# A change to a kernel

A Trainium2 kernel in raw Bass. Each change is traced through the code before it is run; then its result is given, and at the end why.

## The inputs

From the reference program:

~~~python
D_MODEL = 1024
BATCH = 1
SEQ = 128
DEPTH = 2
DEC_BATCH = 1
DEC_SEQ = 512
PAST_LEN = 128
GRID_W = 64
ATTN_WIDTH = 512
N_HEADS = 8
N_KV_HEADS = 2
HEAD_DIM = 64
GQA = N_HEADS // N_KV_HEADS
ROPE_THETA = 10000.0
ROT_PAIRS = HEAD_DIM // 4
Q_BLOCK = 128
SSM_WIDTH = 512
SSM_HEADS = 8
SSM_HEAD_DIM = 64
SSM_GROUPS = 2
SSM_STATE = 64
CONV_W = 5
CHUNK = 128
N_EXPERTS = 16
EC_FACTOR = 2
EXPERT_FF = 1024
EPS = 1e-6
MIX_WIDTH = ATTN_WIDTH + SSM_WIDTH
Q_DIM = N_HEADS * HEAD_DIM
KV_DIM = N_KV_HEADS * HEAD_DIM
BC_DIM = SSM_GROUPS * SSM_STATE
CONV_DIM = SSM_WIDTH + 2 * BC_DIM
IN_DIM = Q_DIM + 2 * KV_DIM + CONV_DIM + SSM_WIDTH + 2 * SSM_HEADS
SPLITS = (Q_DIM, Q_DIM + KV_DIM, Q_DIM + 2 * KV_DIM, Q_DIM + 2 * KV_DIM + CONV_DIM,
          Q_DIM + 2 * KV_DIM + CONV_DIM + SSM_WIDTH)
kernel_name = "hybrid_attn_ssd_ec_diffusion_step"
~~~

The reference program's inputs, by name, type and shape:

~~~text
x_prompt: float32 [1, 128, 1024]
x_sample: float32 [1, 512, 1024]
cache_k: float32 [1, 2, 128, 2, 64]
cache_v: float32 [1, 2, 128, 2, 64]
state_ssm: float32 [1, 2, 2, 8, 64, 64]
c: float32 [1, 1024]
c_ctx: float32 [1024]
norm1: float32 [2, 1024]
norm2: float32 [2, 1024]
ada_w: float32 [2, 1024, 6144]
ada_b: float32 [2, 6144]
w_in: float32 [2, 1024, 2064]
conv_w: float32 [2, 5, 768]
conv_b: float32 [2, 768]
q_norm: float32 [2, 64]
k_norm: float32 [2, 64]
A_log: float32 [2, 2, 8]
dt_bias: float32 [2, 2, 8]
d_skip: float32 [2, 8]
ssm_norm: float32 [2, 512]
w_out: float32 [2, 1024, 1024]
w_router: float32 [2, 1024, 16]
w_gate: float32 [2, 16, 1024, 1024]
w_up: float32 [2, 16, 1024, 1024]
w_down: float32 [2, 16, 1024, 1024]
~~~

## The kernel

This version passes the check below. Parts that the changes do not touch are left out, as marked.

~~~python
from contextlib import ExitStack
import numpy as np
import concourse.bass as bass
from concourse import mybir
F32 = mybir.dt.float32
F32R = mybir.dt.float32r
I32 = mybir.dt.int32
U32 = mybir.dt.uint32
ALU = mybir.AluOpType
ACT = mybir.ActivationFunctionType
AX = mybir.AxisListType
P = 128
D = 1024
KD = D // P
LAYERS = 2
CTX, LAT = 128, 512
TOK = CTX + LAT
NT = TOK // P
HD = 64
HEADS, KVH = 8, 2
GQ = HEADS // KVH
UN = 1 + GQ * LAT // P
XBC = 768
NC_ = XBC // P
# ... lines 25 to 31 left out
GRP = 32
CROW = 32
PAD = 3 * GRP
MAIN = 768
REST = 256
# ... lines 37 to 39 left out
R_ADAB, R_N1, R_N2, R_SN, R_CB, R_CW, R_C, VROWS = 0, 48, 56, 64, 68, 74, 104, 120
B_QN, B_KN, B_AL, B_DTB, B_SK, BCOLS = 0, 64, 128, 144, 160, 168
SETS = ((0, 0, CTX), (1, CTX, LAT))
CW = 132
CL = CW + LAT
XL = CL + 4
def conv_cols(t):
    a = 0 if t == 0 else CW + (t - 1) * P
    return slice(a, a + P)
def build(nc, x_prompt, x_sample, cache_k, cache_v, state, vrows, bparams, rope, ada_first, ada_rest, w_in, w_out,
          w_router, w_exp, x_res, new_k, new_v, new_h):
    ctx = ExitStack()
    with ctx:
        def sb(name, shape, dt=F32):
            return ctx.enter_context(nc.sbuf_tensor(name, shape, dt))
        xn_dram = nc.dram_tensor("normed_rows", (TOK, D), F32, kind="Internal").ap()
        arena = sb("arena", [P, KD * IN_DIM + KD * D])
        RA = sb("RA", [P, NT * D])
# ... lines 58 to 63 left out
        vp = sb("vp", [P, VROWS])
        bp = sb("bp", [P, BCOLS])
        mod = sb("mod", [P, 48, 2])
        amp1 = sb("amp1", [P, KD, 2])
# ... lines 68 to 102 left out
        RC = tb("RC", [P, NT * D])
        RD = tb("RD", [P, NT * 256])
        RE = tb("RE", [P, NC_ * XL])
        RF = tb("RF", [P, NC_ * CL])
# ... lines 107 to 109 left out
        ada1 = sb("ada1", [P, KD, 2 * D])
        PS = ctx.enter_context(nc.psum_tensor("PS", [P, 8 * 512], F32))
        def bank(b, n=512):
            return PS[:, b * 512:b * 512 + n]
        x_t = RA[:, :].rearrange("p (t d) -> p t d", t=NT)
        cat = x_t
# ... lines 116 to 120 left out
        xin = RE[:, :].rearrange("p (c s) -> p c s", c=NC_)
# ... lines 122 to 125 left out
        g1b = RE[:, 0:2 * D].rearrange("p (s d) -> p s d", s=2)
        junk = RE[:, 2 * D:3 * D]
        optmp = RF[:, 0:D]
        mrows = RF[:, 2520:3032]
# ... lines 130 to 150 left out
        xg = RA[0:SLOT, 0:D]
        ys = RA[0:SLOT, D:2 * D]
        hid = RA[:, 2 * D:2 * D + MAIN]
        g2r = RA[0:SLOT, 3 * D:4 * D]
        g2x = RA[96:P, 3 * D:3 * D + 2 * REST].rearrange("p (s c) -> p s c", s=2)
        wa = RE[0:CROW + EXP, 0:LAT]
        wb = RE[0:CROW + EXP, LAT:2 * LAT]
        topv = RE[0:CROW + EXP, 2 * LAT:2 * LAT + CAP_L]
# ... lines 159 to 167 left out
            def at(self, l, n):
                return l * (self.per * self.unit) + (n * self.unit + self.one)
        class Chain:
# ... lines 171 to 175 left out
            def link(self, ins):
                self.n += 1
                ins.then_inc(self.sem, 1)
                self.eng.wait_ge(self.sem, self.rnd * self.per + self.n)
# ... lines 180 to 199 left out
        ada_used = Signal("ada_used", 1)
        ada2_used = Signal("ada2_used", KD)
        rows0 = Signal("rows0", 1)
        rows_act = Signal("rows_act", 1)
        rows_dve = Signal("rows_dve", 1)
        mod_ps = Signal("mod_ps", 1)
# ... lines 206 to 210 left out
        mod_rdy = Signal("mod_rdy", 1)
        ss_rdy = Signal("ss_rdy", 15)
        u_rdy = Signal("u_rdy", 15)
        rstd_rdy = Signal("rstd_rdy", 15)
        xn_rdy = Signal("xn_rdy", 15)
# ... lines 216 to 220 left out
        pads = Signal("pads", 1)
# ... lines 222 to 326 left out
        def _(sp):
# ... lines 328 to 350 left out
            for l in range(LAYERS):
# ... lines 352 to 380 left out
                if l == 0:
                    sp.dma_start(x_res[0:CTX, :], x_prompt).then_inc(x_copied, 16)
                    sp.dma_start(x_res[CTX:TOK, :], x_sample).then_inc(x_copied, 16)
# ... lines 384 to 388 left out
                                 w_exp[bass.ds(E, 1), j * P:(j + 1) * P, :].rearrange("a p n -> (a p) n")
                                 ).then_inc(ew_in[j].sem, 16)
                def gate_up_parts(E):
                    for j in range(4):
                        sp.wait_ge(gu_used.sem, 4 * E + (j - 3))
                        expert_part(E, j)
                def down_parts(E):
                    for j in range(2):
                        sp.wait_ge(dn_used.sem, 2 * E + j)
                        expert_part(E, 4 + j)
                for j in range(6):
                    if j == 0:
                        sp.wait_ge(ip_ps.sem, ip_ps.at(l, 27))
                    elif j == 1:
                        sp.wait_ge(o_ps.sem, o_ps.at(l, GQ + 1))
                    elif j == 4:
                        sp.wait_ge(op_ps.sem, op_ps.at(l, NT))
                    expert_part(l * EXP, j)
                gate_up_parts(l * EXP + 1)
                with sp.Fori(1, EXP - 1) as e:
                    gate_up_parts(l * EXP + e + 1)
                    down_parts(l * EXP + e)
                if l + 1 < LAYERS:
                    sp.wait_ge(stored.sem, stored.at(l, 2 * NT))
                    sp.wait_ge(col_rdy.sem, col_rdy.at(l, 1))
                    vectors(l + 1)
                    first_modulation(l + 1)
                    caches(l + 1)
                down_parts(l * EXP + EXP - 1)
            sp.wait_ge(x_copied, 32)
            sp.wait_ge(stored.sem, stored.at(LAYERS, 0))
            sp.wait_ge(kv_out.sem, kv_out.at(LAYERS, 0))
            sp.wait_ge(h_out.sem, h_out.at(LAYERS, 0))
            sp.wait_ge(landed.sem, landed.at(LAYERS, 0))
        @block.tensor
        def _(pe):
            mm = nc.tensor.matmul
            def transpose_groups(l):
                for g in range(10):
                    if g >= 8:
                        s = (tg_dve, tg_act)[g % 2]
                        pe.wait_ge(s.sem, s.at(l, 1))
                    for i in range(4):
                        t, j = (0, 4 * g + i) if g < 2 else (1 + i, g - 2)
                        if g == 0 or g == 2:
                            pe.wait_ge(xn_rdy.sem, xn_rdy.at(l, t + 1))
                        last = nc.tensor.transpose(bank(g % 8)[:, i * P:(i + 1) * P], x_t[:, t, j * P:(j + 1) * P], ident[:, :])
                    last.then_inc(tg_ps.sem, 1)
            def transposed(l, use):
                pe.wait_ge(tg_dve.sem, tg_dve.at(l, (TG_DVE[1:] + (13,))[use]))
                pe.wait_ge(tg_act.sem, tg_act.at(l, (TG_ACT[1:] + (12,))[use]))
            def tokens_in(l, e):
                n = l * (EXP + 1) + e
                pe.wait_ge(gathered.sem, n * 16 + 16)
                for k in range(8):
                    o = (6 + k // 4) * 512 + (k % 4) * SLOT
                    last = nc.tensor.transpose(PS[:, o:o + SLOT], xg[:, k * P:(k + 1) * P], ident[0:SLOT, 0:SLOT])
                last.then_inc(xT_ps.sem, 1)
            def gate_up(l, e, E):
                pe.wait_ge(xe_rdy.sem, l * (EXP + 1) + (e + 1))
                for k in range(KD):
                    if k % 2 == 0:
                        pe.wait_ge(ew_in[k // 2].sem, E * 16 + 16)
                    w = gate_up_weights(k)
                    for c in range(3):
                        for q in range(4):
                            grp, col_ = (q, c) if q < 3 else (c, 3)
                            last = mm(PS[GRP * q:GRP * (q + 1), c * 512:(c + 1) * 512], xe[:, k, GRP * grp:GRP * (grp + 1)],
                                      w[:, col_, :], start=(k == 0), stop=(k == KD - 1), skip_group_check=True)
                    if k % 2:
                        last.then_inc(gu_used.sem, 1)
            def hidden(E):
                pe.wait_ge(hm_rdy.sem, 3 * E + 3)
                for j in range(6):
                    o = 2560 + j * P if j < 4 else (6 + j - 4) * 512 + 384
                    last = nc.tensor.transpose(PS[:, o:o + P], hid[:, j * P:(j + 1) * P], ident[:, :])
                last.then_inc(ht_ps.sem, 1)
            def down(E):
                pe.wait_ge(ys_rdy.sem, E + 1)
                pe.wait_ge(hd_rdy.sem, E + 1)
                for k in range(KD):
                    if k % 4 == 0:
                        pe.wait_ge(ew_in[4 + k // 4].sem, E * 16 + 16)
                    w = down_weights(k)
                    flags = dict(stop=(k == KD - 1), skip_group_check=True)
                    first = k == 0
                    tok = lambda grp: hdT[:, k, GRP * grp:GRP * (grp + 1)]
                    for q in range(3):
                        mm(PS[GRP * q:GRP * (q + 1), 1536:2048], tok(q), w[:, 0:512], start=first, **flags)
                    for grp in range(2):
                        mm(PS[96:P, 1536 + grp * REST:1536 + (grp + 1) * REST], tok(grp), w[:, MAIN:D],
# ... lines 480 to 482 left out
                    last = mm(PS[96:P, 2048:2304], tok(2), w[:, MAIN:D], start=first, **flags)
# ... lines 484 to 487 left out
            for l in range(LAYERS):
                pe.wait_ge(vec_in.sem, vec_in.at(l, 2))
                nc.tensor.transpose(bank(0, VROWS), vr[0:VROWS, :], ident[0:VROWS, 0:VROWS]).then_inc(vec_ps.sem, 1)
# ... lines 491 to 499 left out
                last.then_inc(ada_used.sem, 1)
                pe.wait_ge(rows_act.sem, rows_act.at(l, 1))
                pe.wait_ge(rows_dve.sem, rows_dve.at(l, 1))
                for i in range(4):
                    last = nc.tensor.transpose(PS[:, 2048 + i * P:2048 + (i + 1) * P], mrows[:, i * P:(i + 1) * P], ident[:, :])
                last.then_inc(mod_ps.sem, 1)
                pe.wait_ge(mod_rdy.sem, mod_rdy.at(l, 1))
# ... lines 507 to 689 left out
                def qk(u):
# ... lines 691 to 698 left out
                    else:
                        for o, n_, k0 in ((0, LAT, 2 * P), (LAT, P, P)):
# ... lines 701 to 705 left out
                def turn(u, g):
# ... lines 707 to 713 left out
                    if g and u:
                        for h in range(KVH):
                            last = nc.tensor.transpose(PS[:, 3072 + h * P:3072 + (h + 1) * P], probs[:, u % 2, h, LAT:LAT + P], ident[:, :])
# ... lines 717 to 760 left out
                for s in range(2):
                    for j in range(KD):
                        o = (s * KD + j) * P
                        last = nc.tensor.transpose(PS[:, o:o + P], mod[:, 16 + j, s:s + 1].to_broadcast([P, P]), ident[:, :])
                last.then_inc(g1_ps.sem, 1)
                values(GQ - 1, (0, 1, 2, 3, 4))
                for g in range(5):
# ... lines 768 to 771 left out
                    b = bank((4, 5, 6, 0, 1)[g])
                    for i in range(4):
                        t, j = (1 + i, 4 + g) if g < 4 else (0, 4 + i)
                        if g == 0 or (g == 4 and i == 0):
                            pe.wait_ge(xn_rdy.sem, xn_rdy.at(l, NT + t + 1))
# ... lines 777 to 782 left out
                def normed_tile(t):
                    pe.wait_ge(xn_rdy.sem, xn_rdy.at(l, 2 * NT + t + 1))
# ... lines 785 to 787 left out
                    for j in range(KD):
                        o = (4 + 2 * (t % 2)) * 512 + j * P
                        last = nc.tensor.transpose(PS[:, o:o + P], x_t[:, t, j * P:(j + 1) * P], ident[:, :])
                    last.then_inc(tg_ps.sem, 1)
                for t in range(NT):
                    if t >= 2:
                        pe.wait_ge(op_ev.sem, op_ev.at(l, t - 1))
                    for hlf in range(2):
                        for k in range(KD):
                            o = (t % 2) * 1024 + hlf * 512
                            w = KD * IN_DIM + k * D + hlf * 512
# ... lines 799 to 807 left out
                for k in range(0, KD, 4):
                    for o, n_, s0 in ((0, LAT, CTX), (LAT, CTX, 0)):
# ... lines 810 to 814 left out
                for t in range(NT):
                    a = (t - 1) * P if t else LAT
                    last = nc.tensor.transpose(PS[:, 1024 + t * P:1024 + (t + 1) * P], lgT[:, a:a + P], ident[:, :])
                last.then_inc(lgt_ps.sem, 1)
                for s in range(2):
                    for j in range(KD):
                        o = 2048 + (s * KD + j) * P
                        last = nc.tensor.transpose(PS[:, o:o + P], mod[:, 40 + j, s:s + 1].to_broadcast([P, P]), ident[:, :])
# ... lines 823 to 849 left out
        def _(act):
# ... lines 851 to 855 left out
            def move_groups(l, amp, shift):
                for g in range(1, 10, 2):
                    act.wait_ge(tg_ps.sem, tg_ps.at(l, g + 1))
                    b = bank(g % 8)
                    if g >= 2:
                        last = put(hT[:, g - 2, CTX:TOK], b, amp(g - 2, 1), shift(g - 2, 1))
                    else:
                        for i in range(4):
                            last = put(hT[:, 4 + i, 0:CTX], b[:, i * P:(i + 1) * P], amp(4 + i, 0), shift(4 + i, 0))
                    last.then_inc(tg_act.sem, 1)
            def put(out, in_, a, s):
                if a is None:
                    return A(out, in_, ACT.Copy)
                if s is None:
                    return A(out, in_, ACT.Copy, scale=a)
                return A(out, in_, ACT.Identity, scale=a, bias=s)
            def shifted(l, t):
                act.wait_ge(tg_ps.sem, tg_ps.at(l, TG_PS[2] + t + 1))
                for j in range(4, KD):
                    o = (4 + 2 * (t % 2)) * 512 + j * P
                    last = put(hT[:, j, t * P:(t + 1) * P], PS[:, o:o + P], amp2[:, j, min(t, 1):min(t, 1) + 1],
                               mod[:, 24 + j, min(t, 1):min(t, 1) + 1])
                last.then_inc(tg_act.sem, 1)
            def silu_gate(E):
                act.wait_ge(gu_used.sem, 4 * E + 4)
                A(hid[0:PAD, 0:512], PS[0:PAD, 0:512], ACT.Silu).then_inc(sg_rdy.sem, 1)
                A(hid[0:PAD, 512:MAIN], PS[0:PAD, 1024:1024 + REST], ACT.Silu).then_inc(sg_rdy.sem, 1)
                A(hid[PAD:P, :].rearrange("p (g c) -> p g c", g=3),
                  PS[PAD:P, 0:1536].rearrange("p (g c) -> p g c", g=3)[:, :, 0:REST], ACT.Silu).then_inc(sg_rdy.sem, 1)
            def hidden_in(E):
                act.wait_ge(ht_ps.sem, E + 1)
                low = bank(5).rearrange("p (j s) -> p j s", j=4)
                high = PS[:, 3072:4096].rearrange("p (j s) -> p j s", j=2)[:, :, 384:512]
                A(hdT[:, 0:4, :], low[:, :, 0:PAD], ACT.Copy)
                A(hdT[:, 4:6, :], high[:, :, 0:PAD], ACT.Copy)
                for g in range(2):
                    A(hdT[:, 6:8, GRP * g:GRP * (g + 1)], low[:, 2 * g:2 * g + 2, PAD:P], ACT.Copy)
                A(hdT[:, 6:8, 2 * GRP:PAD], high[:, :, PAD:P], ACT.Copy).then_inc(hd_rdy.sem, 1)
            for l in range(LAYERS):
                if l:
                    act.wait_ge(landed.sem, landed.at(l, 0))
                src = (x_res[0:CTX, :], x_res[CTX:TOK, :]) if l else (x_prompt, x_sample)
                act.dma_start(x_t[:, 0, :], src[0]).then_inc(x_in.sem, 16)
                act.dma_start(x_t[:, 1:NT, :], src[1].rearrange("(t p) d -> p t d", p=P)).then_inc(x_in.sem, 16)
                act.wait_ge(vp_rdy.sem, vp_rdy.at(l, 1))
# ... lines 901 to 914 stand in the diff
                n = 0
                def evac(out, in_):
                    nonlocal n
                    act.wait_ge(ip_ps.sem, ip_ps.at(l, n + 1))
                    A(out, in_, ACT.Copy).then_inc(ip_ev.sem, 1)
                    n += 1
                def conv_silu(c):
                    act.wait_ge(conv_rdy.sem, conv_rdy.at(l, c + 1))
                    A(cv[:, c, :], cv[:, c, :], ACT.Silu).then_inc(xs_rdy.sem, 1)
                for c in range(NC_):
                    evac(xin[:, c, CW + 2:CW + 2 + LAT], bank(place(n)))
                    evac(xin[:, c, 2:2 + CTX], bank(place(n), CTX))
                    act.wait_ge(ip_ev.sem, ip_ev.at(l, n))
                    A(cv[:, c, :], xin[:, c, 0:CL], ACT.Identity, scale=vp[:, R_CW + c:R_CW + c + 1],
                      bias=vp[:, R_CB + c:R_CB + c + 1]).then_inc(tap0.sem, 1)
                    if c:
                        conv_silu(c - 1)
                def keys_evac(t):
                    nonlocal n
                    b = bank(place(n))
                    act.wait_ge(ip_ps.sem, ip_ps.at(l, n + 1))
                    A(kv_t[:, t, :], b[:, 0:256], ACT.Copy)
                    A(dtr[:, t, :], b[:, 256:272], ACT.Copy).then_inc(ip_ev.sem, 1)
                    n += 1
                def queries_evac(t):
                    evac(q_t[:, t, :].rearrange("p (m g d) -> p g m d", m=GQ, g=KVH),
                         bank(place(n)).rearrange("p (g m d) -> p g m d", g=KVH, m=GQ))
                def tokens_evac(t):
                    act.wait_ge(tok_ps.sem, tok_ps.at(l, t + 1))
                    A(tokx[:, t, :], PS[:, 2048:2688], ACT.Copy).then_inc(tok_ev.sem, 1)
                def clamped(t, r):
                    act.wait_ge(seg_ps.sem, seg_ps.at(l, 2 * t + r + 1))
                    if t >= 2:
                        act.wait_ge(yd_ps.sem, yd_ps.at(l, 2 * (t - 2) + r + 1))
                    for h in range(8):
                        o = 1024 + h * P
                        last = A(EW[t % 2][:, r, h * P:(h + 1) * P], PS[:, o:o + P], ACT.Relu, scale=-1.0, bias=cs[:, r, t, h:h + 1])
                    last.then_inc(c_rdy.sem, 1)
                def decays(t):
                    for r in range(2):
                        act.wait_ge(c_rdy.sem, c_rdy.at(l, 2 * t + r + 1))
# ... lines 956 to 969 left out
                for q in (0, 1):
                    last = A(mrows2[32 * q:32 * q + 2, :, :], PS[32 * q:32 * q + 2, 3072:4096].rearrange("p (b c) -> p b c", b=2), ACT.Copy)
# ... lines 972 to 991 left out
                for t in range(NT):
                    if t == 0:
                        act.wait_ge(hf_ps.sem, hf_ps.at(l, 1))
                        act.wait_ge(h0_ps.sem, h0_ps.at(l, 1))
                        A(hst[:, :, :, :].rearrange("p r m c -> p (r m c)"), bank(6), ACT.Copy).then_inc(hf_ev.sem, 1)
# ... lines 997 to 1000 left out
                    A(z_t[:, t, :], bank(place(n)), ACT.Silu).then_inc(ip_ev.sem, 1)
# ... lines 1002 to 1020 left out
                A(kT, PS[:, 0:768], ACT.Copy).then_inc(qkT_act.sem, 1)
                for t in (3, 4):
                    act.wait_ge(qkT_ps.sem, qkT_ps.at(l, t + 2))
                    A(qT[:, :, t * P:(t + 1) * P], bank(2 + t).rearrange("p (m s) -> p m s", m=GQ), ACT.Copy).then_inc(qkT_act.sem, 1)
# ... lines 1025 to 1028 left out
                def unnormed(n):
# ... lines 1030 to 1032 left out
                    A(o_sb, bank(7), ACT.Copy).then_inc(o_cp.sem, 1)
                for u in range(UN):
# ... lines 1035 to 1039 left out
                    for g in range(KVH):
# ... lines 1041 to 1047 left out
                        else:
                            last = A(probs[:, u % 2, g, :], PS[:, g * 1024:g * 1024 + LAT + P], ACT.Exp,
# ... lines 1050 to 1053 left out
                A(g1b[:, 0, :], PS[:, 0:1024], ACT.Copy)
                A(g1b[:, 1, :], PS[:, 1024:2048], ACT.Copy).then_inc(g1_rdy.sem, 1)
                unnormed(GQ)
                for g in (1, 3):
                    act.wait_ge(tg_ps.sem, tg_ps.at(l, TG_PS[1] + g + 1))
                    A(hT[:, 4 + g, CTX:TOK], bank((4, 5, 6, 0, 1)[g]), ACT.Copy, scale=vp[:, R_SN + g:R_SN + g + 1]).then_inc(tg_act.sem, 1)
                for t in range(NT):
# ... lines 1061 to 1065 left out
                    act.wait_ge(xn_rdy.sem, xn_rdy.at(l, 2 * NT + t + 1))
                    act.dma_start(xn_dram[t * P:(t + 1) * P, :], x_t[:, t, :]).then_inc(stored.sem, 16)
                shifted(l, NT - 1)
                act.wait_ge(lg_ps.sem, lg_ps.at(l, 1))
                A(lgT, PS[:, 0:TOK], ACT.Copy).then_inc(lg_cp.sem, 1)
# ... lines 1071 to 1074 left out
                A(g2r[0:CAP_L, :], PS[0:CAP_L, 3072:4096], ACT.Copy)
                for st in range(2):
                    A(g2x[:, st, :], PS[PAD:P, 3072 - 1024 * st + MAIN:3072 - 1024 * st + D], ACT.Copy)
                A(g2r[CAP_L:SLOT, :], PS[CAP_L:SLOT, 2048:3072], ACT.Copy).then_inc(g2_rdy.sem, 1)
# ... lines 1079 to 1085 left out
        def _(dve):
# ... lines 1087 to 1090 left out
            link = chain.link
            def also(sig, ins, l, n):
                ins.then_inc(sig.sem, 1)
                dve.wait_ge(sig.sem, sig.at(l, n))
            def mean_eps(l, use, t, width):
                i = use * NT + t
                dve.wait_ge(ss_rdy.sem, ss_rdy.at(l, i + 1))
                V.tensor_scalar(rs[:, use, t:t + 1], ss[:, use, t:t + 1], 1.0 / width, EPS, ALU.mult, ALU.add).then_inc(u_rdy.sem, 1)
            def normed(l, use, t, out, src):
                i = use * NT + t
                dve.wait_ge(rstd_rdy.sem, rstd_rdy.at(l, i + 1))
                V.tensor_scalar(out, src, rs[:, use, t:t + 1], None, ALU.mult).then_inc(xn_rdy.sem, 1)
            def move_groups(l, amp, shift):
                for g in range(0, 10, 2):
                    dve.wait_ge(tg_ps.sem, tg_ps.at(l, g + 1))
                    b = bank(g % 8)
                    if g >= 2:
                        last = put(hT[:, g - 2, CTX:TOK], b, amp(g - 2, 1), shift(g - 2, 1))
                    else:
                        for i in range(4):
                            last = put(hT[:, i, 0:CTX], b[:, i * P:(i + 1) * P], amp(i, 0), shift(i, 0))
                    last.then_inc(tg_dve.sem, 1)
            def put(out, in_, a, s):
# ... lines 1114 to 1117 left out
                return V.tensor_scalar(out, in_, a, s, ALU.mult, ALU.add)
            def column(ch, l, e, i, out, sig):
                ins = V.tensor_scalar(out, col[:, i, bass.ds(e, 1)] if not isinstance(e, int) else col[:, i, e:e + 1],
                                      1.0, None, ALU.mult)
                if sig:
                    ins.then_inc(sig.sem, 1)
            def tokens_in(ch, l, e):
                n = l * (EXP + 1) + e
                dve.wait_ge(xT_ps.sem, n + 1)
                for i, (m, op) in enumerate(((amp2[:, :, :], ALU.mult), (mod[:, 24:32, :], ALU.add))):
                    for st, a, w in ((1, 0, CAP_L), (0, CAP_L, CAP_C)):
                        v = m[:, :, st:st + 1].rearrange("p (b j) s -> p b j s", b=2).broadcast_to([P, 2, 4, w])
                        rows = xT_view[:, :, :, a:a + w]
                        out = xe[:, :, a:a + w].rearrange("p (b j) s -> p b j s", b=2) if i else rows
                        ins = V.tensor_tensor(out, rows, v, op)
                    if i == 0:
                        ch.link(ins)
                ins.then_inc(xe_rdy.sem, 1)
            def times_up(E):
                rest = PS[PAD:P, 0:1536].rearrange("p (g c) -> p g c", g=3)[:, :, REST:512]
                hrest = hid[PAD:P, :].rearrange("p (g c) -> p g c", g=3)
                for i, (h_, up) in enumerate(((hid[0:PAD, 0:512], PS[0:PAD, 512:1024]),
                                              (hid[0:PAD, 512:MAIN], PS[0:PAD, 1024 + REST:1536]), (hrest, rest))):
                    dve.wait_ge(sg_rdy.sem, 3 * E + (i + 1))
                    V.tensor_tensor(h_, h_, up, ALU.mult).then_inc(hm_rdy.sem, 1)
            def rows_out(l, e, E):
                dve.wait_ge(landed.sem, E + 1)
                column(None, l, e, 1, idx_s[:, :], None)
                V.tensor_scalar(gcur[:, :].unsqueeze(2), gall[:, :, e:e + 1] if isinstance(e, int) else gall[:, :, bass.ds(e, 1)],
                                1.0, None, ALU.mult).then_inc(idxs_rdy.sem, 1)
                dve.wait_ge(idxs_rdy.sem, E + 1)
                dve.wait_ge(dn_used.sem, 2 * E + 3)
                V.scalar_tensor_tensor(ys[:, 0:MAIN], PS[0:SLOT, 1536:1536 + MAIN], gcur[0:SLOT, 0:1], g2r[:, 0:MAIN],
                                       ALU.mult, ALU.mult)
                for g, n in enumerate((GRP, GRP, CAP_C)):
                    o = 1536 + g * REST
                    ins = V.scalar_tensor_tensor(ys[GRP * g:GRP * g + n, MAIN:D], PS[PAD:PAD + n, o:o + REST], gcur[PAD:PAD + n, g:g + 1],
                                                 g2x[0:n, g // 2, :], ALU.mult, ALU.mult)
                ins.then_inc(ys_rdy.sem, 1)
            for sem in primes:
                V.memset(hold[:, :], 0.0).then_inc(sem, 1)
                dve.wait_ge(sem, 1)
            V.memset(ones[:, :], 1.0).then_inc(dve_consts, 1)
            V.memset(mhalf[:, :], -0.5).then_inc(dve_consts, 1)
            V.memset(top[:, :, :], 0.0).then_inc(dve_consts, 1)
            V.memset(gall[:, :, :], 0.0)
            V.memset(col[:, :, EXP:EXP + 2], 0.0).then_inc(dve_consts, 1)
            dve.wait_ge(dve_consts, 4)
            dve.wait_ge(pool_consts, 5)
            for l in range(LAYERS):
                chain.start(l)
# ... lines 1169 to 1194 stand in the diff
                    for w in range(1, CONV_W):
                        r_ = R_CW + w * NC_ + c
                        ins = V.scalar_tensor_tensor(cv[:, c, :], xin[:, c, w:w + CL], vp[:, r_:r_ + 1], cv[:, c, :], ALU.mult, ALU.add)
                        if w < CONV_W - 1:
                            link(ins)
                    ins.then_inc(conv_rdy.sem, 1)
                dve.wait_ge(ip_ev.sem, ip_ev.at(l, 17))
                link(V.tensor_tensor(dtr[:, :, :], dtr[:, :, :], bp[:, B_DTB:B_DTB + 16].unsqueeze(1).broadcast_to([P, NT, 16]), ALU.add))
                link(V.tensor_scalar(dts[:, :, :], dtr[:, :, :], -1.0, None, ALU.mult))
                also(dt_abs, V.tensor_tensor(dts[:, :, :], dts[:, :, :], dtr[:, :, :], ALU.max), l, 1)
                dve.wait_ge(ks_rdy.sem, ks_rdy.at(l, 1))
                link(V.tensor_reduce(hs[:, :, 8:10], ksq.rearrange("p t (h d) -> p t h d", h=KVH), AX.X, ALU.add))
                V.tensor_scalar(hs[:, :, 8:10], hs[:, :, 8:10], 1.0 / HD, EPS, ALU.mult, ALU.add).then_inc(ku_rdy.sem, 1)
                dve.wait_ge(dt_e.sem, dt_e.at(l, 1))
                link(V.tensor_scalar(dts[:, :, :], dte[:, :, :], 2.0, None, ALU.add))
                link(V.reciprocal(dts[:, :, :], dts[:, :, :]))
                link(V.tensor_tensor(dts[:, :, :], dts[:, :, :], dte[:, :, :], ALU.mult))
                link(V.tensor_tensor(dte[:, :, :], dts[:, :, :], dts[:, :, :], ALU.mult))
                link(V.tensor_scalar(dt_[:, :, :], dte[:, :, :], 1.0 / 15, None, ALU.mult))
                for d in (13, 11, 9, 7, 5, 3):
                    link(V.scalar_tensor_tensor(dt_[:, :, :], dt_[:, :, :], 1.0 / d, dte[:, :, :], ALU.add, ALU.mult))
                link(V.scalar_tensor_tensor(dt_[:, :, :], dt_[:, :, :], 1.0, dts[:, :, :], ALU.add, ALU.mult))
                link(V.tensor_scalar(dtr[:, :, :], dtr[:, :, :], 0.0, None, ALU.max))
                link(V.scalar_tensor_tensor(dt_[:, :, :], dt_[:, :, :], 2.0, dtr[:, :, :], ALU.mult, ALU.add))
                V.scalar_tensor_tensor(adt[:, :, :], dt_[:, :, :], -1.0, negA[:, :].unsqueeze(1).broadcast_to([P, NT, 16]),
                                       ALU.mult, ALU.mult).then_inc(a_rdy.sem, 1)
                dve.wait_ge(rows0_2.sem, rows0_2.at(l, 1))
                dve.wait_ge(ada2_used.sem, ada2_used.at(l, KD))
                for q in (2, 3):
                    ins = V.tensor_copy(mrows2[32 * q:32 * q + 2, :, :], PS[32 * q:32 * q + 2, 3072:4096].rearrange("p (b c) -> p b c", b=2))
                ins.then_inc(rows_dve2.sem, 1)
                dve.wait_ge(rope_in, 16)
                dve.wait_ge(kr_rdy.sem, kr_rdy.at(l, 1))
                k4 = kv_t[:, :, 0:P].rearrange("p t (h d) -> p t h d", h=KVH)
                link(V.tensor_scalar(bp[:, B_QN:B_QN + HD], bp[:, B_QN:B_QN + HD], HD ** -0.5, None, ALU.mult))
                for h in range(KVH):
                    kh = k4[:, :, h, :]
                    link(V.tensor_tensor(kh, kh, hs[:, :, 8 + h:9 + h].broadcast_to([P, NT, HD]), ALU.mult))
                    link(V.tensor_tensor(kh, kh, bp[:, B_KN:B_KN + HD].unsqueeze(1).broadcast_to([P, NT, HD]), ALU.mult))
                    lo, hi = kh[:, :, 0:32], kh[:, :, 32:64]
                    co, si = ropes[:, :, 0:32], ropes[:, :, 32:64]
# ... lines 1236 to 1238 left out
                    link(V.tensor_tensor(ktmp[3], lo, si, ALU.mult))
                    V.tensor_tensor(lo, ktmp[0], ktmp[1], ALU.subtract)
                    ins = V.tensor_tensor(hi, ktmp[2], ktmp[3], ALU.add)
                    if h == KVH - 1:
                        ins.then_inc(k_rdy.sem, 1)
                dve.wait_ge(cs_ps.sem, cs_ps.at(l, 1))
                link(V.tensor_copy(cs[:, :, :, :].rearrange("p a t h -> p (a t h)"), PS[:, 1024:1184]))
# ... lines 1246 to 1248 left out
                also(hp_rdy, V.tensor_copy(hprev[:, 0, :, :].rearrange("p r c -> p (r c)"), bank(3)), l, 1)
# ... lines 1250 to 1257 left out
                def head_sums(t):
                    dve.wait_ge(qs_rdy.sem, qs_rdy.at(l, t + 1))
                    link(V.tensor_reduce(hs[:, t, 0:8], qsq[t % 2].rearrange("p (h d) -> p h d", d=HD), AX.X, ALU.add))
                    V.tensor_scalar(hs[:, t, 0:8], hs[:, t, 0:8], 1.0 / HD, EPS, ALU.mult, ALU.add).then_inc(qu_rdy.sem, 1)
                def head_norms(t):
                    dve.wait_ge(qr_rdy.sem, qr_rdy.at(l, t + 1))
                    qh = q_t[:, t, :].rearrange("p (h d) -> p h d", h=HEADS)
                    link(V.tensor_tensor(qh, qh, hs[:, t, 0:8].unsqueeze(2).broadcast_to([P, 8, HD]), ALU.mult))
                    link(V.tensor_tensor(qh, qh, bp[:, B_QN:B_QN + HD].unsqueeze(1).broadcast_to([P, 8, HD]), ALU.mult))
                    lo, hi = qh[:, :, 0:32], qh[:, :, 32:64]
                    co = ropes[:, t, 0:32].unsqueeze(1).broadcast_to([P, 8, 32])
                    si = ropes[:, t, 32:64].unsqueeze(1).broadcast_to([P, 8, 32])
# ... lines 1270 to 1272 left out
                    link(V.tensor_tensor(qtmp[3], lo, si, ALU.mult))
                    V.tensor_tensor(lo, qtmp[0], qtmp[1], ALU.subtract)
                    V.tensor_tensor(hi, qtmp[2], qtmp[3], ALU.add).then_inc(q_rdy.sem, 1)
                head_sums(0)
                dve.wait_ge(mod_ps2.sem, mod_ps2.at(l, 1))
                modulation(1, bank(6))
                link(modulation(2, bank(7)))
                also(mod_rdy2, V.scalar_tensor_tensor(amp2[:, :, :], mod[:, 32:40, :], 1.0,
                                                      vp[:, R_N2:R_N2 + 8].unsqueeze(2).broadcast_to([P, 8, 2]), ALU.add, ALU.mult), l, 1)
                def masked(t):
                    dve.wait_ge(G_ps.sem, G_ps.at(l, 2 * t + 2))
                    for r in range(2):
                        G2 = bank(5, 256).rearrange("p (g c) -> p g c", g=2)
                        ins = V.tensor_tensor(Gm[t % 2][:, r, :, :], G2, (upto, since)[r][:, :].unsqueeze(1).broadcast_to([P, 2, P]), ALU.mult)
                    also(gm_rdy, ins, l, t + 1)
                def weights(t):
                    for r in range(2):
                        dve.wait_ge(e_rdy.sem, e_rdy.at(l, 2 * t + r + 1))
                        for g in range(2):
                            e_ = EW[t % 2][:, r, g * 512:(g + 1) * 512].rearrange("p (h i) -> p h i", h=GQ)
                            ins = V.tensor_tensor(e_, e_, Gm[t % 2][:, r, g, :].unsqueeze(1).broadcast_to([P, GQ, P]), ALU.mult)
                        ins.then_inc(w_rdy.sem, 1)
                masked(0)
                weights(0)
                for s in range(4):
                    dve.wait_ge(S_ps.sem, S_ps.at(l, s + 1))
                    if s == 0:
                        V.tensor_copy(hctx.rearrange("p r c -> p (r c)"), bank(4)).then_inc(h_rdy.sem, 1)
                        continue
                    dcy = cds[:, s - 1, :, :].rearrange("p r h -> p (r h)").unsqueeze(2).broadcast_to([P, 8, HD])
                    old = hprev[:, s - 1, :, :].rearrange("p r (h c) -> p (r h) c", c=HD)
                    new = hprev[:, s, :, :].rearrange("p r (h c) -> p (r h) c", c=HD)
                    link(V.tensor_tensor(new, old, dcy, ALU.mult))
                    also(h_rdy, V.tensor_tensor(new, new, bank(4 + s).rearrange("p (h c) -> p h c", c=HD), ALU.add), l, s + 1)
                def tile_out(t):
                    y = cat[:, t, 512:1024]
                    dve.wait_ge(skip_rdy.sem, skip_rdy.at(l, t + 1))
                    if t:
                        dve.wait_ge(y_ps.sem, y_ps.at(l, t))
                        for r in range(2):
                            off = PS[:, 3072:4096].rearrange("p (g r c) -> p g r c", g=2, r=2)[:, :, r, :].rearrange("p g (h c) -> p g h c", c=HD)
                            ins = V.tensor_tensor(ytmp2[:, r, :].rearrange("p (g h c) -> p g h c", g=2, c=HD), off,
                                                  ecs[:, r, t, :].rearrange("p (g h) -> p g h", g=2).unsqueeze(3).broadcast_to([P, 2, GQ, HD]), ALU.mult)
                        also(off_ev, ins, l, t)
                        link(V.tensor_tensor(ytmp2[:, 0, :], ytmp2[:, 0, :], ytmp2[:, 1, :], ALU.add))
                        link(V.tensor_tensor(ytmp2[:, 0, :], ytmp2[:, 0, :], xskip[:, t % 2, :], ALU.add))
                    dve.wait_ge(yd_ps.sem, yd_ps.at(l, 2 * t + 2))
                    also(yd_ev, V.tensor_tensor(y, bank(4), ytmp2[:, 0, :] if t else xskip[:, 0, :], ALU.add), l, t + 1)
# ... lines 1321 to 1333 left out
                for t in range(NT):
                    mean_eps(l, 1, t, 512)
                for t in range(3):
                    dve.wait_ge(qkT_ps.sem, qkT_ps.at(l, t + 2))
                    V.tensor_copy(qT[:, :, t * P:(t + 1) * P], bank(2 + t).rearrange("p (m s) -> p m s", m=GQ)).then_inc(qkT_dve.sem, 1)
                def turned(u, g):
# ... lines 1340 to 1343 left out
                    if u == 0:
                        last = V.tensor_copy(pTc[:, g, :], bank(4 + g))
                    else:
                        q_ = slice((t - 1) * P, t * P)
                        last = V.tensor_copy(pT[:, m % 2, g, 0:4, q_], bank(4 + g).rearrange("p (k s) -> p k s", k=4))
# ... lines 1349 to 1356 left out
                def attended(n):
                    dve.wait_ge(r_ps.sem, r_ps.at(l, n + 1))
                    out = hT[:, 0:GQ, 0:P] if n == 0 else hT[:, n - 1, CTX:TOK]
                    shape = (lambda a: a.rearrange("p (m s) -> p m s", m=GQ)) if n == 0 else (lambda a: a)
                    V.tensor_tensor(out, shape(bank(7)), shape(o_sb), ALU.mult).then_inc(o_ev.sem, 1)
                for u in range(UN + 1):
                    if u:
                        turned(u - 1, 0)
                    if u < UN:
                        t, m = unit(u)
                        dve.wait_ge(s_ps.sem, s_ps.at(l, u + 1))
                        for g in range(KVH):
                            if u == 0:
                                ins = V.tensor_reduce(nmax[:, 0, :, g:g + 1], PS[:, g * 1024:g * 1024 + 512].rearrange("p (m s) -> p m s", m=GQ),
                                                      AX.X, ALU.max, negate=True)
                            else:
                                ins = V.tensor_reduce(nmax[:, t, m, g:g + 1], PS[:, g * 1024:g * 1024 + LAT + P], AX.X, ALU.max, negate=True)
                            ins.then_inc(max_rdy.sem, 1)
# ... lines 1375 to 1382 left out
                    if 4 <= u <= 8:
                        normed(l, 1, u - 4, cat[:, u - 4, 512:1024], cat[:, u - 4, 512:1024])
                for g in (0, 2, 4):
                    dve.wait_ge(tg_ps.sem, tg_ps.at(l, TG_PS[1] + g + 1))
                    b = bank((4, 5, 6, 0, 1)[g])
                    if g < 4:
                        ins = V.tensor_scalar(hT[:, 4 + g, CTX:TOK], b, vp[:, R_SN + g:R_SN + g + 1], None, ALU.mult)
                    else:
                        for i in range(4):
                            ins = V.tensor_scalar(hT[:, 4 + i, 0:CTX], b[:, i * P:(i + 1) * P], vp[:, R_SN + i:R_SN + i + 1], None, ALU.mult)
                    ins.then_inc(tg_dve.sem, 1)
# ... lines 1394 to 1396 left out
                def shifted(t):
                    dve.wait_ge(tg_ps.sem, tg_ps.at(l, TG_PS[2] + t + 1))
                    st = min(t, 1)
                    for j in range(4):
                        o = (4 + 2 * (t % 2)) * 512 + j * P
                        ins = V.tensor_scalar(hT[:, j, t * P:(t + 1) * P], PS[:, o:o + P], amp2[:, j, st:st + 1], mod[:, 24 + j, st:st + 1],
                                              ALU.mult, ALU.add)
                    ins.then_inc(tg_dve.sem, 1)
                for t in range(NT):
                    dve.wait_ge(op_ps.sem, op_ps.at(l, t + 1))
                    also(op_ev, V.tensor_tensor(optmp, PS[:, (t % 2) * 1024:(t % 2) * 1024 + 1024], g1b[:, 1 if t else 0, :], ALU.mult), l, t + 1)
                    also(x2_rdy, V.tensor_tensor(xr[:, t, :], xr[:, t, :], optmp, ALU.add), l, t + 1)
                    if t:
                        shifted(t - 1)
                    mean_eps(l, 2, t, D)
                    normed(l, 2, t, x_t[:, t, :], xr[:, t, :])
# ... lines 1413 to 1417 left out
                wide = am[:, :].unsqueeze(2).broadcast_to([P, NT, EXP])
                link(V.tensor_reduce(aff[:, :, :], lg, AX.X, ALU.add))
                link(V.tensor_reduce(am[:, :], aff[:, :, :], AX.X, ALU.max))
                V.tensor_tensor(aff[:, :, :], aff[:, :, :], wide, ALU.subtract).then_inc(lg_sub.sem, 1)
                dve.wait_ge(lg_e.sem, lg_e.at(l, 1))
                link(V.tensor_reduce(am[:, :], aff[:, :, :], AX.X, ALU.add))
                link(V.reciprocal(am[:, :], am[:, :]))
                V.tensor_tensor(aff[:, :, :], aff[:, :, :], wide, ALU.mult).then_inc(aff_rdy.sem, 1)
                dve.wait_ge(affT_ps.sem, affT_ps.at(l, 1))
                V.tensor_copy(wa[0:EXP, :], PS[0:EXP, CTX:TOK])
                link(V.tensor_copy(wa[CROW:CROW + EXP, 0:CTX], PS[0:EXP, 0:CTX]))
                V.memset(hold[:, :], 0.0)
                cur, nxt = wa, wb
                for i in range(CAP_L // 8):
                    o = slice(8 * i, 8 * i + 8)
                    link(V.max(topv[:, o], cur))
                    V.memset(hold[:, :], 0.0)
                    if i + 1 < CAP_L // 8:
                        ins = V.match_replace(nxt, topv[:, o], cur, -1.0)
                        V.max_index(topu[:, o], topv[:, o], cur)
                        link(ins)
                        V.memset(hold[:, :], 0.0)
                    else:
                        link(V.max_index(topu[:, o], topv[:, o], cur))
                        V.memset(hold[:, :], 0.0)
                    cur, nxt = nxt, cur
                for st, rows, a, n in ((1, 0, 0, CAP_L), (0, CROW, CAP_L, CAP_C)):
                    V.tensor_copy(top[0:EXP, 0, a:a + n], topv[rows:rows + EXP, 0:n])
                    ins = V.tensor_scalar(top[0:EXP, 1, a:a + n], topu[rows:rows + EXP, 0:n], float(CTX * st), None, ALU.add)
                ins.then_inc(top_rdy.sem, 1)
# ... lines 1448 to 1452 left out
                also(col_rdy, V.tensor_copy(col[:, :, 0:EXP], PS[0:SLOT, 1024:1280].rearrange("p (i e) -> p i e", i=2)[:, :, 0:EXP]), l, 1)
# ... lines 1454 to 1472 left out
        def _(pool):
            G = nc.gpsimd
            TT = G.tensor_tensor
            def hold_here(before):
                pool.wait_ge(held.sem, before)
                TT(pgate[:, 0:1], pgate[:, 0:1], pgate[:, 0:1], ALU.add).then_inc(held.sem, 1)
# ... lines 1479 to 1496 left out
            def scatter(E, before):
                pool.wait_ge(ys_rdy.sem, E + 2)
                hold_here(before)
                G.indirect_dma_start(out=x_res[:, :], out_offset=bass.IndirectOffsetOnAxis(ap=idx_s[:, 0:1], axis=0),
                                     in_=ys, in_offset=None, compute_op=ALU.add).then_inc(scattered.sem, 16)
            def land(E):
                pool.wait_ge(scattered.sem, E * 16 + 16)
                pool.wait_ge(landed.sem, E + 1)
                TT(pgate[:, 1:2], pgate[:, 1:2], pgate[:, 1:2], ALU.add).then_inc(landed.sem, 1)
            for l in range(LAYERS):
# ... lines 1507 to 1524 left out
                def scaled_inputs(t):
                    for r in range(2):
                        if t >= 2:
                            pool.wait_ge(yd_ps.sem, yd_ps.at(l, 2 * (t - 2) + r + 1))
                        TT(byhead(xdt[t % 2][:, r, :]), byhead(tokx[:, t, 0:512]),
                           dt_[:, t, r * 8:(r + 1) * 8].unsqueeze(2).broadcast_to([P, 8, HD]), ALU.mult).then_inc(xdt_rdy.sem, 1)
                    if t >= 2:
                        pool.wait_ge(yd_ev.sem, yd_ev.at(l, t - 1))
                    TT(byhead(xskip[:, t % 2, :]), byhead(tokx[:, t, 0:512]),
                       bp[:, B_SK:B_SK + 8].unsqueeze(2).broadcast_to([P, 8, HD]), ALU.mult).then_inc(skip_rdy.sem, 1)
# ... lines 1535 to 1538 left out
                for s in range(4):
                    for r, t in ((0, F_STEP[s]), (1, B_STEP[s])):
                        last = TT(byhead(xw[s][:, r * 512:(r + 1) * 512]), byhead(tokx[:, t, 0:512]),
                                  wend[:, r, t, :].unsqueeze(2).broadcast_to([P, 8, HD]), ALU.mult)
# ... lines 1543 to 1580 left out
def rope_table():
    t = np.arange(LAT)
# ... lines 1583 to 1587 left out
    tab[CTX:, 0:32] = np.cos(ang)
    tab[CTX:, 32:64] = np.sin(ang)
    return np.ascontiguousarray(tab.reshape(NT, P, 64).transpose(1, 0, 2))
def by_pairs(w_out):
    heads = w_out[:, 0:HEADS * HD].reshape(LAYERS, KVH, GQ, HD, D).transpose(0, 2, 1, 3, 4).reshape(LAYERS, HEADS * HD, D)
# ... lines 1593 to 1598 left out
def expert_slabs(w_gate, w_up, w_down):
# ... lines 1600 to 1602 left out
    d = w_down.reshape(n, 2, 4, P, D).transpose(0, 1, 3, 2, 4).reshape(n, 2, P, 4096)
    gu = np.concatenate([g[..., 0:512], u[..., 0:512], g[..., 512:MAIN], u[..., 512:MAIN], g[..., MAIN:], u[..., MAIN:]], axis=-1)
    return np.concatenate([gu.reshape(n, 4, P, 4096), d], axis=1).reshape(n, 6 * P, 4096)
def kernel(**inputs):
# ... lines 1607 to 1610 left out
    both = lambda v: np.broadcast_to(v.reshape(1, 8, P), (L, 8, P))
    arrays = {
        "x_prompt": a["x_prompt"].reshape(CTX, D),
        "x_sample": a["x_sample"].reshape(LAT, D),
# ... lines 1615 to 1624 left out
        "ada_first": a["ada_w"][..., 0:2 * D], "ada_rest": a["ada_w"][..., 2 * D:], "w_in": input_groups(a["w_in"]), "w_out": by_pairs(a["w_out"]), "w_router": a["w_router"],
# ... lines 1626 to 1628 left out
    outs = {"x_res": (TOK, D), "new_k": (L, P, P), "new_v": (L, P, P), "new_h": (L, 2, HEADS, HD, HD)}
# ... lines 1630 to 1635 left out
    return (x[0:CTX].reshape(1, CTX, D), x[CTX:TOK].reshape(1, LAT, D),
            np.asarray(r["new_k"]).reshape(1, L, CTX, KVH, HD), np.asarray(r["new_v"]).reshape(1, L, CTX, KVH, HD),
            np.asarray(r["new_h"]).reshape(1, L, 2, HEADS, HD, HD))
~~~

## The check

Each version is built for the chip and then run in the instruction-level simulator with its race detector on. The run must end, and the outputs must be finite and agree with the reference within bounds. A version can fail by a data race, a semaphore race, a deadlock, NaN or inf, wrong values, a read of memory that it has not written, or a refusal by the build. The simulator fills memory that was never written with NaN and refuses most reads of bytes that still belong to an earlier tile. The race detector takes semaphore waits and drains, with what follows from them, as order. Queue order serves between TensorE's matmuls and transposes, except in the row-tile case below; on another engine it does not order a compute instruction's write after an earlier compute instruction's read, whatever the distance. It also counts as data races, when nothing orders them, two engines on one PSUM bank and 32-partition quadrant, reads included; two matmuls from different row tiles of one tiling mode into one bank and quadrant; and two Pool instructions in which different Q7 cores both read or both write the same 16 partitions, the cores being counted from each operand's start partition. A wait on an engine's compute instruction covers its earlier compute instructions. Most reads of SBUF or PSUM bytes last written under another tensor's name are refused, padding included.

## Change 1, to the kernel above

~~~diff
--- before.py
+++ after.py
@@ -901,14 +901,19 @@
                 if l == 0:
                     A(silc[:, :, :].rearrange("p k s -> p s k"), vp[:, R_C:R_C + 16].rearrange("p (s k) -> p s k", s=2),
                       ACT.Silu).then_inc(silc_rdy.sem, 1)
+                def rows_copied():
+                    act.wait_ge(ada_used.sem, ada_used.at(l, 1))
+                    act.wait_ge(rows0.sem, rows0.at(l, 1))
+                    for q in (0, 1):
+                        last = A(mrows[32 * q:32 * q + 2, :], PS[32 * q:32 * q + 2, 512:1024], ACT.Copy)
+                    last.then_inc(rows_act.sem, 1)
+                if l:
+                    rows_copied()
                 act.wait_ge(x_in.sem, x_in.at(l, 2))
                 for t in range(NT):
                     squares(l, 0, t, x_t[:, t, :], PS[:, 1024:2048])
-                act.wait_ge(ada_used.sem, ada_used.at(l, 1))
-                act.wait_ge(rows0.sem, rows0.at(l, 1))
-                for q in (0, 1):
-                    last = A(mrows[32 * q:32 * q + 2, :], PS[32 * q:32 * q + 2, 512:1024], ACT.Copy)
-                last.then_inc(rows_act.sem, 1)
+                if l == 0:
+                    rows_copied()
                 act.wait_ge(mod_rdy.sem, mod_rdy.at(l, 1))
                 move_groups(l, lambda j, s: amp1[:, j, s:s + 1], lambda j, s: mod[:, j, s:s + 1])
                 act.wait_ge(pads.sem, pads.at(l, 1))
@@ -1169,26 +1174,37 @@
                 dve.wait_ge(vec_ps.sem, vec_ps.at(l, 1))
                 also(vp_rdy, V.tensor_copy(vp[:, :], bank(0, VROWS)), l, 1)
                 V.memset(mrows, 0.0).then_inc(rows0.sem, 1)
-                for t in range(NT):
-                    mean_eps(l, 0, t, D)
-                for t in range(NT):
-                    normed(l, 0, t, x_t[:, t, :], x_t[:, t, :])
-                dve.wait_ge(ada_used.sem, ada_used.at(l, 1))
-                dve.wait_ge(rows0.sem, rows0.at(l, 1))
-                for q in (2, 3):
-                    ins = V.tensor_copy(mrows[32 * q:32 * q + 2, :], PS[32 * q:32 * q + 2, 512:1024])
-                ins.then_inc(rows_dve.sem, 1)
-                V.memset(xin[:, :, 0:2], 0.0)
-                V.memset(xin[:, :, 2 + CTX:CW + 2], 0.0)
-                V.memset(xin[:, :, CW + 2 + LAT:XL], 0.0).then_inc(pads.sem, 1)
+                def rows_copied():
+                    dve.wait_ge(ada_used.sem, ada_used.at(l, 1))
+                    dve.wait_ge(rows0.sem, rows0.at(l, 1))
+                    for q in (2, 3):
+                        ins = V.tensor_copy(mrows[32 * q:32 * q + 2, :], PS[32 * q:32 * q + 2, 512:1024])
+                    ins.then_inc(rows_dve.sem, 1)
                 def modulation(b, place):
                     src = place.rearrange("p (i q c) -> p q i c", i=4, q=4)[:, :, :, 0:2]
                     return V.tensor_tensor(mod[:, 16 * b:16 * b + 16, :].rearrange("p (q i) s -> p q i s", q=4), src,
                                            vp[:, 16 * b:16 * b + 16].rearrange("p (q i) -> p q i", q=4).unsqueeze(3).broadcast_to([P, 4, 4, 2]), ALU.add)
-                dve.wait_ge(mod_ps.sem, mod_ps.at(l, 1))
-                link(modulation(0, bank(4)))
-                also(mod_rdy, V.scalar_tensor_tensor(amp1[:, :, :], mod[:, 8:16, :], 1.0,
-                                                     vp[:, R_N1:R_N1 + 8].unsqueeze(2).broadcast_to([P, 8, 2]), ALU.add, ALU.mult), l, 1)
+                def first_rows():
+                    rows_copied()
+                    dve.wait_ge(mod_ps.sem, mod_ps.at(l, 1))
+                    link(modulation(0, bank(4)))
+                    also(mod_rdy, V.scalar_tensor_tensor(amp1[:, :, :], mod[:, 8:16, :], 1.0,
+                                                         vp[:, R_N1:R_N1 + 8].unsqueeze(2).broadcast_to([P, 8, 2]), ALU.add, ALU.mult), l, 1)
+                def pads_cleared():
+                    V.memset(xin[:, :, 0:2], 0.0)
+                    V.memset(xin[:, :, 2 + CTX:CW + 2], 0.0)
+                    V.memset(xin[:, :, CW + 2 + LAT:XL], 0.0).then_inc(pads.sem, 1)
+                if l:
+                    first_rows()
+                    pads_cleared()
+                mean_eps(l, 0, 0, D)
+                for t in range(NT):
+                    if t + 1 < NT:
+                        mean_eps(l, 0, t + 1, D)
+                    normed(l, 0, t, x_t[:, t, :], x_t[:, t, :])
+                if l == 0:
+                    first_rows()
+                    pads_cleared()
                 move_groups(l, lambda j, s: amp1[:, j, s:s + 1], lambda j, s: mod[:, j, s:s + 1])
                 for c in range(NC_):
                     dve.wait_ge(tap0.sem, tap0.at(l, c + 1))
~~~

### Trace

1. Hunks in order.
 - ACT hunk: the copy of `mrows` rows 0-1 and 32-33 out of bank 1 (`PS[...,512:1024]`), with waits `ada_used`, `rows0` and increment `rows_act`, becomes `rows_copied()`. At l=1 it runs before `x_in` and the five `squares`; at l=0 it stays after them. `squares` has `PS[:, 1024:2048]` (banks 2 and 3) as its output argument.
 - DVE hunk, `rows_copied`, `modulation`, `first_rows`, `pads_cleared`: the same instructions as before, wrapped (`mrows`, bank 4, `mod[:,0:16]`, `amp1`, `xin` pads in RE; `rows_dve`, `mod_ps`, `mod_rdy`, `pads`). At l=1 they run before the norms; at l=0 after.
 - DVE norm loop: five `mean_eps` then five `normed` becomes a skewed order, `mean_eps(t+1)` before `normed(t)`. It touches `ss_rdy`, `u_rdy`, `rstd_rdy`, `xn_rdy`, `rs`, `x_t`.

2. Does the ACT move deadlock at l=1? ACT waits `ada_used.at(1,1)`, which PE raises after its modulation matmuls, and `rows0`, which DVE raises by the `mrows` memset right after `vp_rdy`. PE next waits `rows_act` and `rows_dve`, then transposes into `PS[:, 2048...]` and raises `mod_ps`; DVE waits that and raises `mod_rdy`. None of the printed waits in this chain needs x. ACT issues the two x DMAs before it waits for `vp_rdy`, so they do not depend on `rows_copied`. The wait lines of PE's modulation matmuls (491-499) are left out; SP's `first_modulation(l + 1)` for their weights precedes the last `down_parts`. No cycle is visible.

3. Bank 1 and `mrows`: ACT reads quadrants 0 and 1, DVE quadrants 2 and 3, both after `ada_used`. The Trainium skill's PSUM page has different quadrants of one bank safe together. The memset of all `mrows` precedes both copies through `rows0`. That place holds.

4. Pads at l=1 are now written before x has landed. RE also carries `g1b`, `junk`, `wa`, `wb` and `topv`. Pad columns of channel 0 are 0-1, 130-133, 646-647; of channel 3 (base 1944), 2074-2077 lies in `junk`. `topv` and `wa` are DVE's own router buffers; DVE waits `col_rdy` on its own later instruction, and a wait on an engine's compute instruction covers its earlier compute instructions. `g1b` was read in `optmp` instructions, each waited through `op_ev`. Whether another expert buffer lies in RE is in left-out lines and is not assumed.

5. `mod[:,0:16]` and `amp1` at l=1 are written earlier than before. Besides DVE's own `amp1` instruction, which DVE waits through `mod_rdy`, their readers were layer 0's `move_groups`: ACT's end in `tg_act`, which PE waits for before going on, and PE's l=1 vector transpose raises `vec_ps`, on which DVE waits. The overwrite is behind those reads. `modulation(0, bank(4))` reads bank 4 after `mod_ps`; ACT's squares use banks 2 and 3. Separate banks.

6. The norm loop, l=1. Counters relative to the layer: trip t=0: `mean_eps` 0 came before, then `mean_eps` 1, `normed` 0 raises `xn_rdy` to 1, with `ss_rdy` known only to 2. Trip t=1: `mean_eps` 2 waits `ss_rdy` 3, `normed` 1 raises `xn_rdy` to 2. Trip t=3: `mean_eps` 4 waits `ss_rdy` 5, `normed` 3 raises 4. Trip t=4: `normed` 4 raises 5. For each tile `rs` is written and then scaled after `rstd_rdy`, so the values themselves are right. In the old order all five `mean_eps` came first, so the first `xn_rdy` already implied `ss_rdy` at 5, all squares finished. That implication is gone for `xn_rdy` 1 to 3.

7. Who depended on it? PE's `transpose_groups` write `bank(g % 8)`. Group 0: bank 0, t=0, wait `xn_rdy` 1. Group 1: bank 1, t=0; its earlier readers are behind `rows_act` and `rows_dve`. Group 2: `t, j = (1 + i, g - 2)`, so i=0 is t=1, and the wait is `xn_rdy.at(l, 2)`; then a transpose into `bank(2)[:, 0:128]`, that is PS columns 1024-1151, all four quadrants.
 Is ACT done with bank 2 then? `squares(l, 0, 3, x_t[:, 3, :], PS[:, 1024:2048])` and the one for t=4 write banks 2 and 3. `xn_rdy` 2 carries `ss_rdy` 3, hence squares 0, 1 and 2 only. Squares 3 is known done only by `xn_rdy` 3 and squares 4 by `xn_rdy` 4.

8. Does another wait put PE behind squares 4? At l=0 yes: `first_rows` follows all five `normed`, and PE waits `mod_rdy` before its groups; ACT's `rows_act` also follows its squares there. At l=1 both routes vanish: `rows_act` comes from `rows_copied()` ahead of `x_in`, and `mod_rdy` is raised by `first_rows()` before the first `mean_eps`. PE therefore passes `mod_rdy` with no square behind it. Its other printed waits in group 2 are only `xn_rdy`; `tg_dve` and `tg_act` start at g>=8. The text of `squares` and lines 507 onward are left out, but for squares 4 to be covered an unseen PE wait would be needed, and neither hunk adds one.

9. Could the rstd step order it? `rstd_rdy` for tile 1 follows `u_rdy` for tile 1, wherever that runs. It cannot imply the later squares 3 and 4: were it on ACT inside `squares`, it would come before them in that queue. So PE's write to bank 2 and ACT's squares 4 are unordered, on the same bank and quadrants, the same columns too. The PSUM page calls two engines on one bank and quadrant a collision. ACT's squares are output nobody is shown to read, yet they would also overwrite transposed tiles.

10. Remaining places. `x_t` itself: `normed(t)` writes tile t in place after `ss_rdy` t+1, so square t has read it. DVE's `move_groups` comes after its whole norm loop. Operands of the wrapped instructions are unchanged and legal, with no new allocation.

11. Weighing. Deadlock, pads and `mod` reuse close as far as printed. The fault is in layer 1: PE group 2 into bank 2 after `xn_rdy` 2, against ACT's squares of tiles 3 and 4 in banks 2 and 3, with the old orders by `mod_rdy`, `rows_act` and the five leading `mean_eps` all removed together. A detector that between two engines takes only semaphore waits and drains, with what follows from them, as order should report it on every schedule, before any value is compared. The forecast is a data race.

Verdict before the run: it fails with a data race (chance of passing: 6 in 100).

### Result

The version failed with a data race.

~~~text
PsumBankConflict: PSUM bank conflict (core 0): PE WRITE(PS) and the earlier Activation WRITE(PS) both use PSUM bank 2, partitions 0-31, and nothing orders them: the earlier instruction is Activation instruction #410 and engine PE is only synchronized with Activation instructions through #409.
Prior Instruction I-4635 : ACT Activation wait:S[ss_rdy]>=18 out=[dt.float32@PS_set+1024:[[4096, 128], [1, 1024]], dt.float32@ss_set+3:[[15, 128], [1, 1]]] in=[dt.float32@RA_set+3072:[[5120, 128], [1, 1024]], 0, 1, 0] func=ActivationFunctionType.Square  update:S[ss_rdy]++1
Current Instruction I-2263 :  PE Matmult wait:S[xn_rdy]>=17 out=[dt.float32@PS_set+1024:[[4096, 128], [1, 128]]] in=[dt.float32@ident_set:[[128, 128], [1, 128]], dt.float32@RA_set+1024:[[5120, 128], [1, 128]]] start_tensor_calc=True stop_tensor_calc=True is_transpose=True tile_size=(128, 128) tile_position=(0, 0) 
~~~

## Trying a fix

Steps 6 to 9 found it: PE I-2263 is group 2's first transpose, released by xn_rdy>=17, while Activation I-4635, waiting ss_rdy>=18, is the square of tile 3 in bank 2. The repair makes group 2 begin at xn_rdy 19, behind both remaining squares.

~~~diff
--- before.py
+++ after.py
@@ -432,5 +432,5 @@
                         t, j = (0, 4 * g + i) if g < 2 else (1 + i, g - 2)
                         if g == 0 or g == 2:
-                            pe.wait_ge(xn_rdy.sem, xn_rdy.at(l, t + 1))
+                            pe.wait_ge(xn_rdy.sem, xn_rdy.at(l, max(t + 1, NT - 1) if g else 1))
                         last = nc.tensor.transpose(bank(g % 8)[:, i * P:(i + 1) * P], x_t[:, t, j * P:(j + 1) * P], ident[:, :])
                     last.then_inc(tg_ps.sem, 1)
~~~

The fourth `normed` follows `mean_eps(l, 0, 4, D)`, which waits for the fifth `ss_rdy`, so all squares precede PE's first write to bank 2; bank 3 comes later in the same queue. No norm depends on group 2, so no deadlock arises. Groups 0 and 1, the skewed loop and the early rows stay. PE already waited at these counts. The remaining risk is a second fault, perhaps in the early pads or left-out lines. Chance of passing: 87 in 100.

The patched version passed the check.

The pass shows no further fault, deadlock or wrong value in the simulator; the patched version was not run on a chip. The patch cures the race: group 2 waits for the fourth norm, which stands behind all five squares, and its last transpose still waits for the fifth. It gives up the overlap of that group's first two transposes with the norms of tiles 2 and 3. No other printed place needs mending.

## Why change 1 failed

The deciding rule is that two engines may not use one PSUM bank and 32-partition quadrant at the same time; it is in the check and in the Trainium skill's PSUM page. Before the change all five `mean_eps` preceded any `normed`, and `rows_act` and `mod_rdy` came after the squares. By that page a chip could be harmed: overlap in time raises `PSUM_COLLISION` and mostly drops the ScalarE write, and a square landing later would overwrite transposed values.

The trace in hindsight. The forecast was right, by the reported cause. Steps 7 and 8 decided it and hold: `xn_rdy` 2 carries `ss_rdy` 3, and neither `mod_rdy` nor `rows_act` puts PE behind the squares at l=1.

The reported pair is tile 3's square; step 9 followed tile 4's, which step 7 had named beside it. Steps 2, 4 and 8 leaned on left-out lines (PE's modulation waits, other RE buffers, `squares` and unseen PE waits). The failing run settles that no unseen wait covered the square of tile 3. The patched version's pass, as far as the simulator goes, shows no deadlock from the early `rows_copied()` and no race from the early pads.

To carry over. When a change interleaves a loop that used to finish one stage before the next, or moves a semaphore's increment ahead of other work on its engine, recount what each wait now implies, including for scratch output in a PSUM bank that another engine takes over.
